# A change to a kernel

A Trainium2 kernel in raw Bass. Each change is traced through the code before it is run; then its result is given, and at the end why.

## The inputs

From the reference program:

~~~python
D_MODEL = 1024
BATCH = 1
SEQ = 512
DEPTH = 1
PLE_DIM = 256
MLA_HEADS = 4
QK_NOPE_DIM = 128
QK_ROPE_DIM = 64
QK_HEAD_DIM = QK_NOPE_DIM + QK_ROPE_DIM
V_HEAD_DIM = 128
Q_LORA_RANK = 256
KV_LORA_RANK = 128
ROPE_THETA = 10000.0
MLA_WIDTH = MLA_HEADS * V_HEAD_DIM
Q_BLOCK = 128
MLSTM_HEADS = 4
MLSTM_HEAD_DIM = 128
MLSTM_WIDTH = MLSTM_HEADS * MLSTM_HEAD_DIM
CONV_WIDTH = 4
CHUNK = 64
D_MIX = MLA_WIDTH + MLSTM_WIDTH
IN_SIZES = (Q_LORA_RANK, KV_LORA_RANK, QK_ROPE_DIM, MLSTM_WIDTH, MLSTM_WIDTH, MLSTM_WIDTH, MLSTM_WIDTH, MLSTM_HEADS, MLSTM_HEADS)
D_IN = sum(IN_SIZES)
D_FF = ((8 * D_MODEL + 3 * 256 - 1) // (3 * 256)) * 256
EPS = 1e-6
DIFF_HEADS = 4
DIFF_HEAD_DIM = 64
DIFF_WIDTH = DIFF_HEADS * 2 * DIFF_HEAD_DIM
FOX_HEADS = 8
FOX_HEAD_DIM = 64
FOX_WIDTH = FOX_HEADS * FOX_HEAD_DIM
MIX_WIDTH = DIFF_WIDTH + FOX_WIDTH
IN_COLS = 3 * DIFF_WIDTH + 3 * FOX_WIDTH + FOX_HEADS
D_FF_2 = 4 * D_MODEL
N_BUCKETS = 32
MAX_DISTANCE = 128
NEG = -1e30
def setup_inputs(seed=0):
    out = dict(first_inputs(seed))
    for name, value in second_inputs(seed + 1).items():
        if name != "x":
            out[name + "_2"] = value
    return out
def setup_inputs(seed=0):
    import zlib
    import numpy as np
    out = dict(_drawn_inputs(seed))
    spreads = {}
    factors = {'q_norm': 4.841,
     'kv_norm': 2.756,
     'conv_b': 14.835,
     'gate_bias_i': 200.0,
     'b_f_2': 48.032,
     'lam_q1_2': 200.0,
     'lam_k1_2': 4.229,
     'lam_q2_2': 120.336,
     'lam_k2_2': 21.592,
     'subln_g_2': 2.743,
     'mlstm_norm': 5.226}
    for name, (base, spread) in spreads.items():
        noise = np.random.default_rng([zlib.crc32(name.encode()), seed]).standard_normal(out[name].shape)
        drawn = base * np.exp(spread * noise) if base else spread * noise
        out[name] = __import__('jax').numpy.asarray(drawn.astype(out[name].dtype))
    for name, factor in factors.items():
        out[name] = (out[name] * factor).astype(out[name].dtype)
    return out
~~~

## The kernel

This version passes the check below. Parts that the changes do not touch are left out, as marked.

~~~python
import math
from contextlib import ExitStack
import numpy as np
import concourse.bass as bass
from concourse import mybir
F32 = mybir.dt.float32
F32R = mybir.dt.float32r
I32 = mybir.dt.int32
ALU = mybir.AluOpType
ACT = mybir.ActivationFunctionType
AXIS_X = mybir.AxisListType.X
P = 128
S = 512
ST = S // P
# ... lines 15 to 19 left out
ML_H, ML_D, ML_W, TAPS = 4, 128, 512, 4
# ... lines 21 to 42 left out
SLAB = 8
# ... lines 44 to 50 left out
GROUP = 4
SLAB0, NSLABS = {}, 0
for _name, _n in PHASES:
    SLAB0[_name] = NSLABS
# ... lines 55 to 74 left out
SPLITS = ([f"mv{t}" for t in range(ST)] + ["r"] + [f"mq{h}" for h in range(4)] + [f"mk{h}" for h in range(4)]
          + ["cq0", "cq1", "ckv", "kpe0", "kpe1", "qpe0", "qpe1"] + [f"v{t}" for t in range(ST)]
          + ["kn0", "qn0", "kn1", "qn1", "kn2", "qn2", "kn3", "qn3", "p0", "p1"]
          + [f"dv{t}" for t in range(ST)] + ["dq0", "dk0"] + [f"bias{h}" for h in range(4)]
          + ["dq1", "dk1", "dq2", "dk2", "dq3", "dk3", "fq0", "fk0", "fq1", "fk1"]
          + [f"fv{t}" for t in range(ST)] + ["ncum", "fq2", "fk2", "fq3", "fk3"])
SPLIT_NO = {name: n for n, name in enumerate(SPLITS)}
# ... lines 82 to 90 stand in the diff
_s = _e = _u = _h = 0
for _name in ATTN:
    SCORE0[_name], EXP0[_name], UNIT0[_name], HEAD0[_name] = _s, _e, _u, _h
    _s += HEADS[_name] * ST * PER_UNIT[_name][0]
    _e += HEADS[_name] * ST * PER_UNIT[_name][1]
    _u += HEADS[_name] * ST
    _h += HEADS[_name]
# ... lines 98 to 111 stand in the diff
def at_head(a, step, lag):
    h = (step - lag) // ST
    return h if step >= lag and (step - lag) % ST == 0 and h < HEADS[a] else None
def first_turn(it):
    return isinstance(it, int) and it == 0
def plan_psum(sem):
    uses, freed = {}, {}
    def use(key, bank, full, free, turns=1, step=0):
        uses[key] = (bank, freed.get(bank), full)
        freed[bank] = (free[0], free[1] + (turns - 1) * step)
    def slab(name, n=0):
        return (sem.slab_used, SLAB0[name] + n + 1)
    def split(name):
        return (sem.operand_lo, SPLIT_NO[name] + 1)
    def stat(name, used, value, bank_of=STAT_BANK):
        n = NORM_NO[name]
        use(("stat", name), bank_of, (sem.stat_ready, n + 1), (sem.root_done, n + 1))
        use(("spread", name), bank_of, (sem.spread_ready, n + 1), (used, value))
    def fill(key):
        if key[:2] in ("kn", "qn"):
            filled = slab({"k": "ukv", "q": "uq"}[key[0]]) if key[2] == "3" else (sem.operand_filled, SPLIT_NO[key] + 1 - SPLIT_NO["kn1"])
# ... lines 133 to 149 stand in the diff
                n = SCORE0[a] + per * u + j
                if a == "ml" and j == 1:
                    free = (sem.gated, u + 1)
                else:
                    free = (sem.exp_done, EXP0[a] + PER_UNIT[a][1] * u + j + 1)
                use(("score", a, u, j), SCORE_BANKS[n % 3], (sem.score_ready, n + 1), free)
            n = UNIT0[a] + u
            use(("pT", a, u), PT_BANKS[n % 2], (sem.pT_ready, n + 1), (sem.pT_lo, n + 1))
# ... lines 158 to 164 stand in the diff
    stat("attn_pre", sem.rstd_copied, 1)
    use("gates1", 4, slab("gates1"), (sem.gate_rows, 2))
    for n, name in enumerate([f"mq{h}" for h in range(4)] + [f"mk{h}" for h in range(4)]):
        use(name, (5, 6, 0, 1, 2, 3, 5, 6)[n], slab(name[:2], int(name[2])), (sem.conv_in, n + 1))
# ... lines 169 to 176 stand in the diff
        use(f"qpe{n}", n, slab("uqpe"), (sem.rope_read, 2 + n // 2))
    for t in range(ST):
        use(f"v{t}", 4 + t, (sem.values_ready, t + 1), split(f"v{t}"))
    use("kn0", 0, (sem.first_head, 1), split("kn0"))
    use("qn0", 1, (sem.first_head, 2), split("qn0"))
    attention("mla")
    for i in range(2):
        use(("out1", i), i, (sem.slab_used, SLAB0["out1"] + i + 1), (sem.sq_done, SQ0["attn_post"] + i + 1), 4, 2)
    stat("attn_post", sem.y_scaled, KD)
    stat("ffn_pre", sem.rstd_copied, 2)
    def glu_free(i):
        return (sem.gate_scaled if i % 2 == 0 else sem.up_scaled, i // 2 + 1)
    for i in range(GROUP):
        use(("first", "glu", i), i, (sem.slab_used, SLAB0["glu"] + GROUP), glu_free(i))
    for i in range(4):
        use(("glu", i), (4, 5, 6, 0)[i], (sem.slab_used, SLAB0["glu"] + i + 1), glu_free(i), KF1 // 2, 2)
    for i in range(2):
        use(("down1", i), i, (sem.slab_used, SLAB0["down1"] + 3 * i + 3), (sem.sq_done, SQ0["ffn_post"] + i + 1), 4, 2)
    stat("ffn_post", sem.y_scaled, 2 * KD)
    for n in range(KD):
        use(f"proj{n}", (2, 3, 4, 5, 6, 0, 1, 2)[n], (sem.slab_used, SLAB0["proj"] + n // 4 + 1), (sem.proj_done, n + 1))
    for i in range(GROUP):
        use(("first", "ple", i), 3 + i, (sem.slab_used, SLAB0["ple"] + GROUP), (sem.ple_sigmoid, i + 1))
    for i in range(2):
        use(("ple", i), i, (sem.slab_used, SLAB0["ple"] + i + 1), (sem.ple_sigmoid, i + 1), 4, 2)
    for t in range(ST):
        use(f"dv{t}", t, slab("dv", 3), split(f"dv{t}"))
    stat("pre_2", sem.rstd_copied, 3)
    for h in range(DF_H):
        use(("bias", h), (4, 5, 6, 4)[h], (sem.bias_ready, h + 1), (sem.bias_row, h + 1))
    for n, name in enumerate(("dq0", "dk0", "dq1")):
        use(name, (5, 6, 4)[n], slab(name), (sem.projected, n + 1))
# ... lines 209 to 231 left out
        self.slab_hi = new("slab_hi")
        self.slab_lo = new("slab_lo")
# ... lines 234 to 262 left out
        self.operand_hi = new("operand_hi")
        self.operand_lo = new("operand_lo")
# ... lines 265 to 271 left out
        self.pT_ready = new("pT_ready")
        self.pT_hi = new("pT_hi")
        self.pT_lo = new("pT_lo")
        self.ctx_ready = new("ctx_ready")
# ... lines 276 to 278 left out
        self.mix_lo = new("mix_lo")
        self.rank_copied = new("rank_copied")
# ... lines 281 to 285 left out
        self.rope_read = new("rope_read")
# ... lines 287 to 298 left out
        self.projected = new("projected")
# ... lines 300 to 318 left out
def build(nc, xT, pT_in, pos_in, cols_in, square_in, onehot_in, relb_in, stream, out):
    scratch = nc.dram_tensor("bias_rows", [DF_H, P, S], F32, kind="Internal").ap()
    with ExitStack() as ctx:
        def sb(name, shape, dt):
            return ctx.enter_context(nc.sbuf_tensor(name, shape, dt))
        h_sb = sb("residual", [P, KD, S], F32)
# ... lines 325 to 331 stand in the diff
        square_r = sb("square_r", [P, 2, P], F32R)
# ... lines 333 to 339 stand in the diff
        sub_gain = sb("sub_gain", [P, 1], F32)
        lam_inv = sb("lam_inv", [P, 1], F32)
        bank = [ctx.enter_context(nc.psum_tensor(f"bank{n}", [P, S], F32)) for n in range(8)]
        ident, mask, ones = square[:, 0], square[:, 1], square[:, 2]
        ident_r, mask_r = square_r[:, 0], square_r[:, 1]
        def t(n):
            return tiles[:, n]
        def ar(n):
            return arena[:, n]
        def col(name, n=0):
            return cols[:, COLS[name] + n:COLS[name] + n + 1]
        sem = Semaphores(lambda name: ctx.enter_context(nc.semaphore(name)))
        uses = plan_psum(sem)
        slab_loaded = [ctx.enter_context(nc.semaphore(f"slab_loaded{n}")) for n in range(2)]
        x_loaded = [ctx.enter_context(nc.semaphore(f"x_loaded{k}")) for k in range(KD)]
        def full(eng, key, it=0, step=0):
            b, _, (filled, value) = uses[key]
            eng.wait_ge(filled, at(value, it, step))
            return bank[b]
        def bias_tile(part, h):
# ... lines 360 to 365 stand in the diff
            if a == "df":
                return (2 * v) % 8
            return v % 4
        def exp_slot(a, v, j):
            if a == "ml":
                return (2 * v) % 4
            if a == "df":
# ... lines 373 to 382 left out
        def _(sp):
# ... lines 384 to 389 left out
            with sp.Fori(1, NSLABS // 2) as it:
                for n in range(2):
                    sp.wait_ge(sem.slab_lo, it * 2 + (n - 1))
                    load(it * 2 + n, n)
            for n in range(NSLABS // 2 * 2, NSLABS):
                sp.wait_ge(sem.slab_lo, n - 1)
# ... lines 396 to 420 left out
        def _(pe):
            def claim(key):
                b, before, _ = uses[key]
# ... lines 424 to 426 left out
            def three(o, ws, xs, first, last):
                pe.matmul(o, ws[0], xs[0], start=first, stop=False)
                pe.matmul(o, ws[0], xs[1], start=False, stop=False)
                return pe.matmul(o, ws[1], xs[0], start=False, stop=last)
            def slab(n, slot, blk, width=P):
                return [w[:, slot, blk * P:blk * P + width] for w in (w_hi, w_lo)]
# ... lines 433 to 442 left out
            def features(key, slot, blk, xs):
                o = claim(key)
                for k, x in enumerate(xs):
                    last = three(o[:, :], slab(0, slot, blk + k), x, k == 0, k == len(xs) - 1)
                return last
            def tokens(key, name, fresh=None):
                for n in range(KD // 2):
                    slot = arrived(name, n)
                    for k in (2 * n, 2 * n + 1):
                        if fresh is not None:
                            u_ready(fresh, k)
                        for i in range(ST):
# ... lines 455 to 457 left out
                            last = three(o[:, :], x, w, k == 0, k == KD - 1)
                    last.then_inc(sem.slab_used, 1)
            def group(keys, name, r):
                for n in range(KD // 2):
                    slot = arrived(name, n)
                    for k in (2 * n, 2 * n + 1):
                        u_ready(r, k)
                        for i, key in enumerate(keys):
                            o = claim(key) if k == 0 else bank[uses[key][0]]
                            last = three(o[:, :], slab(0, slot, (k % 2) * GROUP + i), u(k), k == 0, k == KD - 1)
                    last.then_inc(sem.slab_used, 1)
            def stat(name):
                n = NORM_NO[name]
                o = claim(("stat", name))
                if ADDS[name]:
                    pe.wait_ge(sem.ssum_done, ADD0[name] + ADDS[name])
                else:
                    pe.wait_ge(sem.sq_done, SQ0[name] + 1)
                for i in range(ST):
                    last = pe.matmul(o[:, i:i + 1], t(SSUM)[:, i * P:(i + 1) * P], ones[:, 0:1], start=True, stop=True)
                last.then_inc(sem.stat_ready, 1)
            def spread(name):
                o = claim(("spread", name))
                n = NORM_NO[name]
                pe.wait_ge(sem.rstd_done, n + 1)
                for i in range(ST):
                    last = pe.matmul(o[:, i * P:(i + 1) * P], rstds[:, n, i:i + 1].to_broadcast([P, P]), ident, start=True, stop=True)
                last.then_inc(sem.spread_ready, 1)
            def projection(key):
                features(key, arrived(key), 0, [u(k) for k in range(KD)]).then_inc(sem.slab_used, 1)
            def attention(a, score, values, tail, fill=projection):
# ... lines 489 to 504 stand in the diff
                    v = step - LAG_T
                    if 0 <= v < units:
                        i = v % ST
                        o = claim(("pT", a, v))
                        pe.wait_ge(sem.probs_ready, UNIT0[a] + v + 1)
                        src = PROB + prob_slot(a, v)
# ... lines 511 to 520 stand in the diff
            pe.wait_ge(sem.lambda_product, 1)
            pe.matmul(claim("lambda")[:, 0:2], square[0:DF_D, 2], lam_prod[0:DF_D, :], start=True,
                      stop=True).then_inc(sem.lambda_ready, 1)
            pe.wait_ge(sem.square_cast, 1)
            tokens("mv", "mv", fresh=0)
            stat("attn_pre")
            features("gates1", arrived("gates1"), 0, [u(k) for k in range(KD)]).then_inc(sem.slab_used, 1)
            spread("attn_pre")
            for name in ("mq", "mk"):
                for h in range(ML_H):
                    features(f"{name}{h}", arrived(name, h), 0, [u(k) for k in range(KD)]).then_inc(sem.slab_used, 1)
                    if name == "mk" and h == 0:
                        o = claim("gate_cols")
                        pe.wait_ge(sem.gate_scanned, 1)
                        for n in range(2):
                            for i in range(ST):
                                c = (n * ST + i) * ML_H
                                last = pe.transpose(o[:, c:c + ML_H], tiles[0:ML_H, TMP + n, i * P:(i + 1) * P], square[0:ML_H, 0, 0:ML_H])
                        last.then_inc(sem.gate_cols_ready, 1)
            def ml_score(n, h, i):
                w = (i + 1) * P
                o = claim(("score", "ml", n, 0))
                if i == 0:
                    pe.wait_ge(sem.operand_lo, SPLIT_NO[f"mk{h}"] + 1)
                if n == 0:
                    pe.wait_ge(sem.sel_set, 1)
                sel = arena[0:ML_H, SEL + h // 4, (h % 4) * P:(h % 4 + 1) * P]
                pe.matmul(o[:, 0:w], sel, arena[0:ML_H, ROWS_HI, 0:w], start=True, stop=False)
                pe.matmul(o[:, 0:w], sel, arena[0:ML_H, ROWS_LO, 0:w], start=False, stop=False)
                pe.matmul(o[:, i * P:w], ident_r, mask_r, start=False, stop=True).then_inc(sem.score_ready, 1)
                o = claim(("score", "ml", n, 1))
# ... lines 552 to 559 stand in the diff
            spread("ckv")
            slot = arrived("uqpe")
            pe.wait_ge(sem.operand_lo, SPLIT_NO["cq1"] + 1)
            for n in range(4):
                last = features(f"qpe{n}", slot, 2 * n, [u(0), u(1)])
            last.then_inc(sem.slab_used, 1)
            slot = arrived("ukv")
            pe.wait_ge(sem.operand_lo, SPLIT_NO["ckv"] + 1)
            for i in range(ST):
                x = [part[:, 2, i * P:(i + 1) * P] for part in (u_hi, u_lo)]
                three(claim(f"v{i}")[:, :], x, slab(0, slot, 4, S), True, True).then_inc(sem.values_ready, 1)
# ... lines 571 to 573 left out
            def mla_fill(key):
                h = int(key[2])
                last = features(key, ukv, h, [u(2)]) if key[0] == "k" else features(key, uq, 2 * h, [u(0), u(1)])
                last.then_inc(sem.slab_used if h == MLA_H - 1 else sem.operand_filled, 1)
            def mla_score(n, h, i):
                w = (i + 1) * P
                o = claim(("score", "mla", n, 0))
                if i == 0:
                    pe.wait_ge(sem.operand_lo, SPLIT_NO[f"qn{h}"] + 1)
# ... lines 583 to 588 left out
            def output_projection(name, norm, heads):
                pe.wait_ge(sem.mix_lo, heads)
                def turn(it):
                    for i in range(2):
# ... lines 593 to 597 left out
                        for k in range(KD):
                            last = three(o[:, :], slab(0, slot, k), pair(MIX_HI + k, MIX_LO + k), k == 0, k == KD - 1)
# ... lines 600 to 608 left out
            def glu(it):
                for i in range(4):
# ... lines 611 to 614 left out
                    for k in range(KD):
                        last = three(o[:, :], slab(0, slot, k), u(k), k == 0, k == KD - 1)
# ... lines 617 to 622 left out
            def down1(it):
                for i in range(2):
                    o = None
                    for n in range(3):
# ... lines 627 to 632 left out
                        for k in range(SLAB * n, min(SLAB * n + SLAB, KF1)):
                            if first_turn(it) and i == 0:
                                pe.wait_ge(sem.hidden_lo, k + 1)
                            last = three(o[:, :], slab(0, slot, k % SLAB), pair(k, KF1 + k), k == 0, k == KF1 - 1)
# ... lines 637 to 642 left out
            for n in range(2):
                slot = arrived("proj", n)
                for m in range(4):
                    last = features(f"proj{4 * n + m}", slot, 2 * m, [u(6), u(7)])
# ... lines 647 to 650 left out
            def ple(it):
                for i in range(2):
# ... lines 653 to 657 left out
                    for k in range(KD):
                        last = three(o[:, :], slab(0, slot, k), u(k), k == 0, k == KD - 1)
# ... lines 660 to 708 left out
            for half in range(2):
                first_loop = 0 if half else GROUP // 2
                def up(it, half=half, first_loop=first_loop):
                    for i in range(2):
# ... lines 713 to 717 left out
                        for k in range(KD):
                            last = three(o[:, :], slab(0, slot, k), u(k), k == 0, k == KD - 1)
# ... lines 720 to 725 left out
                def down(it, half=half):
                    for i in range(2):
                        o = None
                        for n in range(2):
                            slot = arrived(f"down_{half}", 2 * i + n, it, 4)
                            if n == 0:
                                key = ("down", half, i)
                                free = sem.half_copied if half == 0 else sem.half_added
# ... lines 734 to 736 left out
                            for k in range(SLAB * n, SLAB * n + SLAB):
                                if first_turn(it) and i == 0:
                                    pe.wait_ge(sem.hidden_lo, KF1 + half * HALF2 + k + 1)
                                last = three(o[:, :], slab(0, slot, k % SLAB), pair(k, HALF2 + k), k == 0, k == HALF2 - 1)
# ... lines 741 to 747 left out
        def _(act):
            def slab_hi(s, it=0, step=0):
                s += 1
                if isinstance(it, int) and at(s, it, step) >= NSLABS:
                    return
                act.wait_ge(slab_loaded[s % 2], at((s // 2 + 1) * 16, it, step // 2 * 16))
                if s >= 2:
                    act.wait_ge(sem.slab_used, at(s - 1, it, step))
                nc.scalar.activation(w_hi[:, s % 2], raw[:, s % 2], ACT.Copy).then_inc(sem.slab_hi, 1)
            def operand_hi(name, dst, src, scale=1.0):
                nc.scalar.activation(dst, src, ACT.Copy, scale=scale).then_inc(sem.operand_hi, 1)
# ... lines 759 to 773 left out
            def pre_hi(r, ready, s, norm=None, gain=None, also=None):
                for k in range(KD):
# ... lines 776 to 778 left out
                    nc.scalar.activation(u_hi[:, k], h_sb[:, k], ACT.Copy, scale=col(gain, k) if gain else 1.0).then_inc(sem.u_hi, 1)
# ... lines 780 to 785 left out
            def rows_of_factors(name):
                nc.scalar.activation(t(RSTD), full(act, ("spread", name))[:, :], ACT.Copy).then_inc(sem.rstd_copied, 1)
# ... lines 788 to 792 left out
            def attention(a, softmax, head, filled=None):
                units = HEADS[a] * ST
                per = PER_UNIT[a][1]
                slots = 4
                for step in range(units + LAG_TAIL):
                    v = step - LAG_EXP
                    if 0 <= v < units:
                        if a != "ml" and v >= slots:
                            act.wait_ge(sem.pT_ready, UNIT0[a] + v - slots + 1)
                        for j in range(per):
                            softmax(v, v // ST, v % ST, j)
                    v = step - LAG_T
                    if 0 <= v < units:
# ... lines 806 to 814 stand in the diff
                        slab_hi(SLAB0[FILLS[a][step]])
                    head(step)
            def softmax_exp(a):
                def run(n, h, i, j):
                    e = EXP0[a] + PER_UNIT[a][1] * n + j
                    w = (i + 1) * P
                    act.wait_ge(sem.negmax_done, e - ML_H * ST + 1)
                    o = bank[uses[("score", a, n, j)][0]]
# ... lines 823 to 835 left out
            nc.scalar.activation(e_row, e_row, ACT.Exp, scale=-1.0).then_inc(sem.act_step, 1)
            act.wait_ge(sem.act_step, 1)
            nc.scalar.activation(l_row, e_row, ACT.Ln, bias=cols[0:ML_H, COLS["one"]:COLS["one"] + 1]).then_inc(sem.gate_log, 1)
# ... lines 839 to 847 left out
            for n in range(8):
# ... lines 849 to 851 left out
                if n >= 2:
                    act.wait_ge(sem.operand_lo, SPLIT_NO["mq0"] + n - 1)
# ... lines 854 to 858 left out
                if n == 5:
# ... lines 860 to 862 left out
                    nc.scalar.activation(exp_m[:, :], o[:, half:2 * half], ACT.Exp, scale=-1.0).then_inc(sem.gate_cols_done, 1)
            convolved(7)
            def ml_filled(key):
                if key == "mo3":
                    for h in range(ML_H):
                        act.wait_ge(sem.gate_in, h + 1)
                        nc.scalar.activation(t(MO + h), t(MO + h), ACT.Sigmoid).then_inc(sem.out_gate, 1)
            def ml_exp(n, h, i, j):
                w = (i + 1) * P
                o = full(act, ("score", "ml", n, 0))
                if n >= 2:
                    act.wait_ge(sem.gated, n - 1)
                nc.scalar.activation(tiles[:, PROB + exp_slot("ml", n, 0), 0:w], o[:, 0:w], ACT.Exp,
                                     bias=neg_m[:, i * ML_H + h:i * ML_H + h + 1]).then_inc(sem.exp_done, 1)
            def normed_head(a, mix, ctx_first):
                def run(step):
# ... lines 879 to 898 stand in the diff
            act.wait_ge(sem.angle_reduced, 1)
# ... lines 900 to 906 stand in the diff
            root("ckv", KV_RANK)
            act.wait_ge(sem.slab_used, SLAB0["kpe"] + 1)
            for n, name in enumerate(("cq0", "cq1", "ckv")):
                act.wait_ge(sem.rank_scaled, n + 1)
                operand_hi(name, u_hi[:, n], t(PROB + n))
            act.wait_ge(sem.rope_added, 1)
            for n in range(2):
                operand_hi(f"kpe{n}", arena[n * ROPE:(n + 1) * ROPE, A_KPE_H], tiles[0:ROPE, TMP])
# ... lines 915 to 930 left out
            def plain_head(a, rows):
                def run(step):
                    h = at_head(a, step, LAG_HEAD)
                    if h is not None:
                        r, tile = rows(h)
                        nc.scalar.activation(arena[r, MIX_HI + tile], full(act, ("ctx", a, h))[r, :], ACT.Copy).then_inc(sem.mix_hi, 1)
# ... lines 937 to 981 left out
            def keep_projection(k):
                for n in range(k + 1 if k else 0, min(k + 2, KD)):
                    act.wait_ge(sem.y_scaled, KD + n + 1)
                    nc.scalar.activation(t(n), full(act, f"proj{n}")[:, :], ACT.Copy).then_inc(sem.proj_done, 1)
            pre_hi(2, lambda k: act.wait_ge(sem.h_done, KD + k + 1), SLAB0["ple"], also=keep_projection)
            def ple(it):
                for i in range(2):
# ... lines 989 to 993 left out
                    nc.scalar.activation(t(TMP + i), o[:, :], ACT.Sigmoid).then_inc(sem.ple_sigmoid, 1)
# ... lines 995 to 997 left out
            slab_hi(SLAB0["dq0"])
            tokens_hi("dv", VH, "pre_2")
            for b in range(DF_H):
                nc.scalar.activation(t(PROB + b), full(act, ("bias", b))[:, :], ACT.Copy).then_inc(sem.bias_row, 1)
            rows_of_factors("pre_2")
            def projected_hi(key):
# ... lines 1004 to 1010 stand in the diff
            slab_hi(SLAB0["dq1"])
            act.wait_ge(sem.bias_loaded, 16)
            for b in range(DF_H):
                operand_hi(f"bias{b}", bias_tile(0, b), tiles[:, MO + b, 0:BIAS_W])
# ... lines 1015 to 1022 left out
            nc.scalar.activation(e_row, e_row, ACT.Exp, scale=-1.0).then_inc(sem.act_step, 1)
# ... lines 1024 to 1078 left out
        def _(dve):
# ... lines 1080 to 1084 left out
            def tt(o, a, b, op):
                return nc.vector.tensor_tensor(o, a, b, op)
            def stt(o, a, s, b, op0, op1, accum_out=None):
                return nc.vector.scalar_tensor_tensor(o, a, s, b, op0, op1, accum_out=accum_out)
            def low(dst, src, hi, scale=1.0):
                if isinstance(scale, float) and scale == 1.0:
                    return tt(dst, src, hi.bitcast(F32), ALU.subtract)
                return stt(dst, src, scale, hi.bitcast(F32), ALU.mult, ALU.subtract)
            def slab_lo(s, it=0, step=0):
                s += 1
                if isinstance(it, int) and at(s, it, step) >= NSLABS:
                    return
                dve.wait_ge(sem.slab_hi, at(s + 1, it, step))
                low(w_lo[:, s % 2], raw[:, s % 2], w_hi[:, s % 2]).then_inc(sem.slab_lo, 1)
            def operand_lo(name, dst, src, hi, scale=1.0):
                dve.wait_ge(sem.operand_hi, SPLIT_NO[name] + 1)
                low(dst, src, hi, scale).then_inc(sem.operand_lo, 1)
# ... lines 1102 to 1140 left out
            def post_norm(name, gain, then=None):
# ... lines 1142 to 1145 left out
                def scaled(k):
                    if k >= 2:
                        dve.wait_ge(sem.h_done, done + k - 1)
                    stt(t(TMP + k % 2), t(k), col(gain, k), factor[:, :], ALU.mult, ALU.mult).then_inc(sem.y_scaled, 1)
                scaled(0)
                for k in range(KD):
# ... lines 1152 to 1154 left out
                    tt(h_sb[:, k], h_sb[:, k], t(TMP + k % 2), ALU.add).then_inc(sem.h_done, 1)
# ... lines 1156 to 1159 left out
            def attention(a, normalise, maxima, head, taken, split=None):
                units = HEADS[a] * ST
                for step in range(units + LAG_TAIL):
                    v = step - LAG_LO
                    if 0 <= v < units:
# ... lines 1165 to 1172 stand in the diff
                    if maxima and step < units:
                        maxima(step)
                    if step - 1 in FILLS[a] and split:
                        split(FILLS[a][step - 1])
                    if step in FILLS[a] and a != "mla":
                        slab_lo(SLAB0[FILLS[a][step]])
# ... lines 1179 to 1241 left out
            tt(r, r, a, ALU.subtract).then_inc(sem.r_done, 1)
            dve.wait_ge(sem.r_done, 1)
            link(nc.vector.tensor_tensor_scan(m, r, r, 0.0, ALU.max, ALU.max))
            tt(bm, m, a, ALU.add).then_inc(sem.gate_scanned, 1)
# ... lines 1246 to 1251 left out
            for n in range(8):
# ... lines 1253 to 1259 left out
                tt(o, z[:, :], t(RSTD), ALU.mult).then_inc(sem.conv_in, 1)
# ... lines 1261 to 1263 left out
                for d in range(1, TAPS):
                    ins = stt(acc[:, d:S], o[:, 0:S - d], col("conv_w", (TAPS - 1 - d) * 8 + n), acc[:, d:S], ALU.mult, ALU.add)
                    if d < TAPS - 1:
                        link(ins)
                ins.then_inc(sem.conv_done, 1)
            convolved(7)
            def rank(key):
# ... lines 1271 to 1280 stand in the diff
                    tt(t(MO + h), z[:, :], t(RSTD), ALU.mult).then_inc(sem.gate_in, 1)
            dve.wait_ge(sem.gate_cols_done, 1)
            def ml_gate(step, units):
                v = step - LAG_NORM
                if not 0 <= v < units:
# ... lines 1286 to 1291 left out
                if v >= 2:
                    dve.wait_ge(sem.pT_ready, UNIT0["ml"] + v - 1)
                p = tiles[:, PROB + prob_slot("ml", v), 0:w]
                stt(p, o[:, 0:w], 1.0, tiles[:, PROB + exp_slot("ml", v, 0), 0:w], ALU.mult, ALU.mult,
                    accum_out=rowsum[:, e:e + 1]).then_inc(sem.gated, 1)
                dve.wait_ge(sem.gated, v + 1)
                den, least, inv = (x[:, c:c + 1] for x, c in ((rowsum, e), (exp_m, i * ML_H + h), (rowinv, e)))
                link(stt(inv, den, -1.0, least, ALU.mult, ALU.max))
                link(tt(inv, inv, den, ALU.max))
                link(nc.vector.reciprocal(inv, inv))
                nc.vector.tensor_scalar(p, p, rowinv[:, e:e + 1], None, ALU.mult).then_inc(sem.probs_ready, 1)
            def mix_low(a, h, r, tile, src):
# ... lines 1304 to 1323 stand in the diff
            link(nc.vector.tensor_copy(turns_, t(POS).bitcast(I32)))
            link(nc.vector.tensor_scalar(ang, turns_, col("inv_freq"), None, ALU.mult))
            magic = 1.5 * 2.0 ** 23
            link(nc.vector.tensor_scalar(turns_, ang, 1.0 / (2.0 * math.pi), magic, ALU.mult, ALU.add))
# ... lines 1328 to 1330 left out
            part3 = 2.0 * math.pi - part1 - part2
            for part in (part1, part2, part3):
                link(stt(ang, turns_, -part, ang, ALU.mult, ALU.add))
            bound = float(np.float32(3.1415925))
# ... lines 1335 to 1342 stand in the diff
            dve.wait_ge(sem.rank_copied, 2)
            for n in range(2):
                stt(t(PROB + n), t(PROB + n), col("q_norm", n), factor[:, :], ALU.mult, ALU.mult).then_inc(sem.rank_scaled, 1)
            dve.wait_ge(sem.rope_tables, 1)
            o = full(dve, "kpe")
            low_rows, high_rows = slice(0, ROPE), slice(ROPE, P)
            link(tt(tiles[low_rows, TMP], o[low_rows, :], tiles[low_rows, COS], ALU.mult))
            tt(tiles[low_rows, TMP + 1], o[high_rows, :], tiles[high_rows, SIN], ALU.mult).then_inc(sem.rope_read, 1)
            dve.wait_ge(sem.rope_read, 1)
            link(tt(tiles[low_rows, TMP], tiles[low_rows, TMP], tiles[low_rows, TMP + 1], ALU.add))
            tt(tiles[low_rows, TMP], tiles[low_rows, TMP], tiles[low_rows, RSTD], ALU.mult).then_inc(sem.rope_added, 1)
            factor = rstd("ckv")
            dve.wait_ge(sem.rank_copied, 3)
            stt(t(PROB + 2), t(PROB + 2), col("kv_norm"), factor[:, :], ALU.mult, ALU.mult).then_inc(sem.rank_scaled, 1)
# ... lines 1357 to 1361 left out
            for n in range(2):
                o, swapped = full(dve, f"qpe{2 * n}"), full(dve, f"qpe{2 * n + 1}")
                dve.wait_ge(sem.operand_lo, SPLIT_NO["qpe0" if n else "kpe1"] + 1)
                link(tt(t(TMP), o[:, :], t(COS), ALU.mult))
                tt(t(TMP + 1), swapped[:, :], t(SIN), ALU.mult).then_inc(sem.rope_read, 1)
                dve.wait_ge(sem.rope_read, 2 + n)
                tt(t(TMP), t(TMP), t(TMP + 1), ALU.add).then_inc(sem.rope_added, 1)
# ... lines 1369 to 1386 left out
                        mix_low(a, h, r, tile, bank[uses[("ctx", a, h)][0]][r, :])
# ... lines 1388 to 1437 left out
            def ple(m):
# ... lines 1439 to 1442 left out
                tt(gate, gate, t(m), ALU.mult).then_inc(sem.ple_scaled, 1)
                dve.wait_ge(sem.ple_scaled, m + 1)
                tt(h_sb[:, m], h_sb[:, m], gate, ALU.add).then_inc(sem.h_done, 1)
# ... lines 1446 to 1448 left out
                pre_lo(k, 3, SLAB0["dv"], "pre_2", "ln_attn_pre_2")
            slab_lo(SLAB0["dq0"])
            tokens_lo("dv", VH, VL, "pre_2")
            have_factors(3)
# ... lines 1453 to 1466 stand in the diff
            projected("dk0")
            projected_lo("dk0")
            slab_lo(SLAB0["dq1"])
            for b in range(DF_H):
                operand_lo(f"bias{b}", bias_tile(1, b), tiles[:, MO + b, 0:BIAS_W], bias_tile(0, b))
            projected("dq1")
            projected_lo("dq1")
            def differential(v, e, w):
                p0, p1 = (tiles[:, PROB + exp_slot("df", v, j), 0:w] for j in range(2))
                link(tt(lam_inv[:, :], rowinv[:, e + 1:e + 2], lam[:, :], ALU.mult))
                link(nc.vector.tensor_scalar(p1, p1, lam_inv[:, 0:1], None, ALU.mult))
                return stt(p0, p0, rowinv[:, e:e + 1], p1, ALU.mult, ALU.subtract)
            def df_head(step):
                h = at_head("df", step, LAG_HEAD)
                if h is not None:
# ... lines 1482 to 1500 stand in the diff
            c = COLS["b_f_2"]
            o = full(dve, "gates2")
            link(tt(f, o[rows, :], tiles[rows, RSTD], ALU.mult))
            nc.vector.tensor_scalar(f, f, cols[rows, c:c + 1], None, ALU.add).then_inc(sem.forget_row, 1)
# ... lines 1505 to 1672 left out
~~~

## The check

Each version is built for the chip and then run in the instruction-level simulator with its race detector on. The run must end, and the outputs must be finite and agree with the reference within bounds. A version can fail by a data race, a semaphore race, a deadlock, NaN or inf, wrong values, a read of memory that it has not written, or a refusal by the build. The simulator fills memory that was never written with NaN and refuses most reads of bytes that still belong to an earlier tile.

## Change 1, to the kernel above

~~~diff
--- before.py
+++ after.py
@@ -82,9 +82,9 @@
 ATTN = ["ml", "mla", "df", "fx"]
 HEADS = {"ml": ML_H, "mla": MLA_H, "df": DF_H, "fx": FX_H}
 PER_UNIT = {"ml": (2, 1), "mla": (1, 1), "df": (2, 2), "fx": (1, 1)}
-FILLS = {"ml": {0: "mo0", 1: "mo1", 2: "mo2", 3: "mo3", 16: "cq0", 20: "cq1"},
+FILLS = {"ml": {0: "mo0", 1: "mo1", 2: "mo2", 3: "mo3", 16: "cq0", 17: "cq1", 18: "ckv", 19: "kpe"},
          "mla": {0: "kn1", 1: "qn1", 3: "kn2", 4: "qn2", 6: "kn3", 7: "qn3"},
-         "df": {0: "dk1", 1: "dq2", 2: "dk2", 3: "dq3", 4: "dk3", 5: "fq0", 6: "fk0", 8: "fq1", 12: "fk1"},
+         "df": {0: "dk1", 1: "dq2", 2: "dk2", 3: "dq3", 4: "dk3", 5: "fq0", 6: "fk0", 8: "fq1", 9: "fk1"},
          "fx": {0: "fq2", 1: "fk2", 2: "fq3", 3: "fk3"}}
 PROJECTED = ["dq0", "dk0", "dq1", "dk1", "dq2", "dk2", "dq3", "dk3", "fq0", "fk0", "fq1", "fk1", "fq2", "fk2", "fq3", "fk3"]
 SCORE0, EXP0, UNIT0, HEAD0 = {}, {}, {}, {}
@@ -98,14 +98,14 @@
 NEXP = _e
 LAG_EXP, LAG_NORM, LAG_T, LAG_LO, LAG_PV = 1, 2, 3, 4, 5
 LAG_HEAD = LAG_PV + ST
-LAG_TAIL = LAG_HEAD
+LAG_TAIL = LAG_HEAD + 2
+PAIR_START, PAIR_COLS = (0, 3 * P), 11 * P
 MIX_HI, MIX_LO, SET = 0, 8, 16
 QH, QL, KH, KL, VH, VL, ROWS_HI, ROWS_LO, SEL, BIAS = (SET + n for n in (0, 4, 8, 12, 16, 20, 24, 25, 26, 24))
 A_QPE_H, A_QPE_L, A_KH, A_KL, A_KPE_H, A_KPE_L, A_VH, A_VL = (SET + n for n in (8, 10, 12, 16, 20, 21, 22, 26))
 ARENA = SET + 30
-PROB, MO, TMP, SSUM, SQ, SPARE, RSTD, NTILES = 0, 4, 8, 10, 11, 13, 14, 15
+PROB, MO, TMP, SSUM, SQ, RSTD, NTILES = 0, 4, 8, 10, 11, 13, 14
 COS, SIN, POS = 4, 5, 6
-Z_SLOTS = (TMP, SPARE)
 GEMM_BANKS, SCORE_BANKS, PT_BANKS, CTX_BANKS, STAT_BANK = (0, 1, 2, 3), (0, 1, 2), (3, 4), (5, 6), 7
 def at(n, it, per):
     return it * per + n
@@ -133,17 +133,15 @@
             use(key, STAT_BANK, filled, split(key))
         elif key[:2] == "mo":
             use(key, STAT_BANK, slab(key), (sem.gate_in, int(key[2]) + 1))
-        elif key[:2] == "cq":
-            use(key, STAT_BANK, slab(key), (sem.rank_copied, int(key[2]) + 1))
         else:
             use(key, STAT_BANK, slab(key), (sem.projected, PROJECTED.index(key) + 1))
     def attention(a, tail=None):
         per, _ = PER_UNIT[a]
         for step in range(HEADS[a] * ST + LAG_TAIL):
-            if tail and at_head(a, step, LAG_HEAD) is not None:
-                h = at_head(a, step, LAG_HEAD)
+            if tail and at_head(a, step, LAG_HEAD + 1) is not None:
+                h = at_head(a, step, LAG_HEAD + 1)
                 stat(f"{a}{h}", sem.head_normed, tail + h)
-            if step in FILLS[a]:
+            if step in FILLS[a] and step < HEADS[a] * ST:
                 fill(FILLS[a][step])
         for u in range(HEADS[a] * ST):
             for j in range(per):
@@ -158,7 +156,7 @@
             if u % ST == ST - 1:
                 n = HEAD0[a] + u // ST
                 free = {"ml": (sem.sq_done, SQ0.get(f"ml{u // ST}", 0) + 1), "df": (sem.ctx_scaled, u // ST + 1)}
-                use(("ctx", a, u // ST), CTX_BANKS[n % 2], (sem.ctx_ready, UNIT0[a] + u + 1), free.get(a, (sem.mix_lo, n + 1)))
+                use(("ctx", a, u // ST), CTX_BANKS[n % 2], (sem.ctx_ready, (UNIT0[a] + u + 1) // 2), free.get(a, (sem.mix_lo, n + 1)))
     use("lambda", 0, (sem.lambda_ready, 1), (sem.lambda_exp, 1))
     for t in range(ST):
         use(f"mv{t}", t, slab("mv", 3), split(f"mv{t}"))
@@ -169,8 +167,9 @@
         if n == 4:
             use("gate_cols", 4, (sem.gate_cols_ready, 1), (sem.gate_cols_done, 1))
     attention("ml", 1)
-    use("ckv", 2, slab("ckv"), (sem.rank_copied, 3))
-    use("kpe", 3, slab("kpe"), (sem.rope_read, 1))
+    for n, name in enumerate(("cq0", "cq1", "ckv")):
+        use(name, n, slab(name), (sem.rank_copied, n + 1))
+    use("kpe", 0, slab("kpe"), (sem.rope_read, 1))
     stat("cq", sem.rank_scaled, 2)
     stat("ckv", sem.rank_scaled, 3, 6)
     for n in range(4):
@@ -325,7 +324,7 @@
         u_hi, u_lo = sb("u_hi", [P, KD, S], F32R), sb("u_lo", [P, KD, S], F32R)
         arena = sb("arena", [P, ARENA, S], F32R)
         tiles = sb("tiles", [P, NTILES, S], F32)
-        probsT = sb("probsT", [P, 2, 2, S], F32R)
+        probsT = sb("probsT", [P, 2, PAIR_COLS], F32R)
         raw = sb("raw_slab", [P, 2, SLAB * P], F32)
         w_hi, w_lo = sb("w_hi", [P, 2, SLAB * P], F32R), sb("w_lo", [P, 2, SLAB * P], F32R)
         square = sb("square", [P, 3, P], F32)
@@ -333,7 +332,7 @@
         cols = sb("cols", [P, NCOLS], F32)
         negmax = sb("negmax", [P, NEXP], F32)
         rowsum = sb("rowsum", [P, NEXP], F32)
-        rowinv = sb("rowinv", [P, NEXP], F32)
+        rowinv = negmax
         roots, rstds = sb("roots", [P, len(NORMS), ST], F32), sb("rstds", [P, len(NORMS), ST], F32)
         neg_m, exp_m = sb("neg_m", [P, ML_H * ST], F32), sb("exp_m", [P, ML_H * ST], F32)
         lam_prod, lam_exp, lam = sb("lam_prod", [P, 2], F32), sb("lam_exp", [P, 2], F32), sb("lam", [P, 1], F32)
@@ -360,6 +359,15 @@
             flat = arena[:, BIAS:BIAS + 6].rearrange("p t n -> p (t n)")
             at_ = (part * DF_H + h) * BIAS_W
             return flat[:, at_:at_ + BIAS_W]
+        def transposed(part, i):
+            start, n = PAIR_START[i // 2], i // 2 * 2 + 2
+            if i == 0:
+                return probsT[:, part, 0:P].rearrange("p (j q) -> p j q", q=P)
+            if i == 1:
+                return probsT[:, part, P:3 * P].rearrange("p (j q) -> p j q", q=P)
+            return probsT[:, part, start:start + n * 2 * P].rearrange("p (j q) -> p j q", q=2 * P)[:, 0:i + 1, i % 2 * P:(i % 2 + 1) * P]
+        def by_key_tile(o, w):
+            return o[:, 0:w].rearrange("p (j q) -> p j q", q=P)
         def prob_slot(a, v):
             if a == "ml":
                 return (2 * v + 1) % 4
@@ -489,16 +497,31 @@
                 units = HEADS[a] * ST
                 for step in range(units + LAG_TAIL):
                     v = step - LAG_PV
-                    if 0 <= v < units:
+                    if 0 <= v < units and v % 2:
                         h, i = v // ST, v % ST
                         b, before, _ = uses[("ctx", a, h)]
-                        if i == 0 and before:
+                        if i == 1 and before:
                             pe.wait_ge(*before)
-                        n = UNIT0[a] + v
-                        pe.wait_ge(sem.pT_lo, n + 1)
-                        for j in range(i + 1):
-                            x = [probsT[:, n % 2, part, j * P:(j + 1) * P] for part in range(2)]
-                            last = three(bank[b][:, i * P:(i + 1) * P], values(h, j), x, j == 0, j == i)
+                        pe.wait_ge(sem.pT_lo, UNIT0[a] + v + 1)
+                        both, alone = bank[b][:, (i - 1) * P:(i + 1) * P], bank[b][:, i * P:(i + 1) * P]
+                        for j in (0, i, *range(1, i)):
+                            c = PAIR_START[i // 2] + j * 2 * P
+                            w = values(h, j)
+                            if j == i:
+                                c += P if i > 1 else 0
+                                x = [probsT[:, part, c:c + P] for part in range(2)]
+                                three(alone, w, x, False, False)
+                            else:
+                                x = [probsT[:, part, c:c + 2 * P] for part in range(2)]
+                                pe.matmul(both, w[0], x[0], start=j == 0, stop=False)
+                            if j == 0:
+                                first_w, first_x = w, x
+                                continue
+                            if j < i:
+                                pe.matmul(both, w[0], x[1], start=False, stop=False)
+                                pe.matmul(both, w[1], x[0], start=False, stop=False)
+                        pe.matmul(both, first_w[0], first_x[1], start=False, stop=False)
+                        last = pe.matmul(both, first_w[1], first_x[0], start=False, stop=True)
                         last.then_inc(sem.ctx_ready, 1)
                     if step < units:
                         score(step, step // ST, step % ST)
@@ -511,10 +534,10 @@
                         for j in range(i + 1):
                             last = pe.transpose(o[:, j * P:(j + 1) * P], tiles[:, src, j * P:(j + 1) * P], ident)
                         last.then_inc(sem.pT_ready, 1)
-                    if tail and at_head(a, step, LAG_HEAD) is not None:
-                        stat(f"{a}{at_head(a, step, LAG_HEAD)}")
                     if tail and at_head(a, step, LAG_HEAD + 1) is not None:
-                        spread(f"{a}{at_head(a, step, LAG_HEAD + 1)}")
+                        stat(f"{a}{at_head(a, step, LAG_HEAD + 1)}")
+                    if tail and at_head(a, step, LAG_HEAD + 3) is not None:
+                        spread(f"{a}{at_head(a, step, LAG_HEAD + 3)}")
                     if step in FILLS[a]:
                         fill(FILLS[a][step])
             pe.wait_ge(sem.square_loaded, 16)
@@ -552,8 +575,6 @@
                 three(o[:, 0:w], pair(QH + h, QL + h, cols_=slice(i * P, w)), pair(KH + h, KL + h, cols_=slice(0, w)),
                       True, True).then_inc(sem.score_ready, 1)
             attention("ml", ml_score, lambda h, j: pair(VH + j, VL + j, cols_=slice(h * P, (h + 1) * P)), True)
-            projection("ckv")
-            projection("kpe")
             stat("cq")
             stat("ckv")
             spread("cq")
@@ -806,9 +827,9 @@
                         n = UNIT0[a] + v
                         w = (v % ST + 1) * P
                         o = full(act, ("pT", a, v))
-                        if n >= 2:
-                            act.wait_ge(sem.ctx_ready, n - 1)
-                        nc.scalar.activation(probsT[:, n % 2, 0, 0:w], o[:, 0:w], ACT.Copy).then_inc(sem.pT_hi, 1)
+                        if n >= 4:
+                            act.wait_ge(sem.ctx_ready, n // 2 - 1)
+                        nc.scalar.activation(transposed(0, v % ST), by_key_tile(o, w), ACT.Copy).then_inc(sem.pT_hi, 1)
                     if step - 1 in FILLS[a]:
                         filled(FILLS[a][step - 1])
                     if step in FILLS[a] and a != "mla":
@@ -879,20 +900,21 @@
                     h = at_head(a, step, LAG_HEAD)
                     if h is not None:
                         ctx_first(h)
+                    h = at_head(a, step, LAG_HEAD + 1)
+                    if h is not None:
                         root(f"{a}{h}", P, "eps" if a == "ml" else "eps_down")
-                    h = at_head(a, step, LAG_HEAD + 2)
+                    h = at_head(a, step, LAG_HEAD + 4)
                     if h is not None:
                         act.wait_ge(sem.head_normed, (0 if a == "ml" else ML_H) + h + 1)
                         nc.scalar.activation(ar(MIX_HI + mix + h), t(TMP + 1), ACT.Copy).then_inc(sem.mix_hi, 1)
                 return run
             def ml_ctx(h):
                 o = full(act, ("ctx", "ml", h))
-                if h:
-                    act.wait_ge(sem.mix_lo, HEAD0["ml"] + h)
+                if h >= 2:
+                    act.wait_ge(sem.mix_lo, HEAD0["ml"] + h - 1)
                 nc.scalar.activation(t(SQ + h % 2), o[:, :], ACT.Copy)
                 square_into(f"ml{h}", 0, o[:, :])
             attention("ml", ml_exp, normed_head("ml", 4, ml_ctx), ml_filled)
-            slab_hi(SLAB0["ckv"])
             for n in range(2):
                 act.wait_ge(sem.rank_copied, n + 1)
                 square_into("cq", n, t(PROB + n))
@@ -900,7 +922,6 @@
             nc.scalar.activation(t(SIN), t(POS), ACT.Sin, scale=col("sign"))
             act.wait_ge(sem.angle_abs, 1)
             nc.scalar.activation(t(COS), t(POS + 1), ACT.Sin, scale=-1.0, bias=col("half_pi")).then_inc(sem.rope_tables, 1)
-            slab_hi(SLAB0["kpe"])
             root("cq", Q_RANK)
             act.wait_ge(sem.rank_copied, 3)
             square_into("ckv", 0, t(PROB + 2))
@@ -1004,7 +1025,7 @@
                 n, h = PROJECTED.index(key), int(key[2])
                 scale = {"dq": DF_SCALE, "fq": FX_SCALE}.get(key[:2], 1.0)
                 act.wait_ge(sem.projected, n + 1)
-                operand_hi(key, ar((QH if key[1] == "q" else KH) + h), t(Z_SLOTS[n % 2]), scale)
+                operand_hi(key, ar((QH if key[1] == "q" else KH) + h), t(TMP), scale)
             projected_hi("dq0")
             slab_hi(SLAB0["dk0"])
             projected_hi("dk0")
@@ -1165,8 +1186,8 @@
                         n = UNIT0[a] + v
                         w = (v % ST + 1) * P
                         dve.wait_ge(sem.pT_hi, n + 1)
-                        low(probsT[:, n % 2, 1, 0:w], bank[uses[("pT", a, v)][0]][:, 0:w],
-                            probsT[:, n % 2, 0, 0:w]).then_inc(sem.pT_lo, 1)
+                        low(transposed(1, v % ST), by_key_tile(bank[uses[("pT", a, v)][0]], w),
+                            transposed(0, v % ST)).then_inc(sem.pT_lo, 1)
                     normalise(step, units)
                     if step - 1 in FILLS[a] and taken:
                         taken(FILLS[a][step - 1])
@@ -1271,10 +1292,10 @@
                 n = ("cq0", "cq1", "ckv").index(key)
                 tt(t(PROB + n), full(dve, key)[:, :], t(RSTD), ALU.mult).then_inc(sem.rank_copied, 1)
             def ml_taken(key):
-                if key[:2] == "cq":
-                    dve.wait_ge(sem.pT_ready, UNIT0["ml"] + ML_H * ST - (0 if key == "cq1" else 1))
+                if key[0] == "c":
+                    dve.wait_ge(sem.pT_ready, UNIT0["ml"] + ML_H * ST - (key == "cq0"))
                     rank(key)
-                else:
+                elif key[0] == "m":
                     h = int(key[2])
                     z = full(dve, key)
                     dve.wait_ge(sem.operand_lo, SPLIT_NO["mk3"] + 1)
@@ -1304,20 +1325,19 @@
                 dve.wait_ge(sem.mix_hi, HEAD0[a] + h + 1)
                 low(arena[r, MIX_LO + tile], src, arena[r, MIX_HI + tile]).then_inc(sem.mix_lo, 1)
             def ml_head(step):
-                h = at_head("ml", step, LAG_HEAD + 1)
+                h = at_head("ml", step, LAG_HEAD + 2)
                 if h is not None:
                     inverse_root(f"ml{h}")
-                h = at_head("ml", step, LAG_HEAD + 2)
+                h = at_head("ml", step, LAG_HEAD + 3)
                 if h is not None:
                     factor = rstd(f"ml{h}")
                     link(stt(t(TMP), t(SQ + h % 2), col("mlstm_norm", h), factor[:, :], ALU.mult, ALU.mult))
                     dve.wait_ge(sem.out_gate, h + 1)
                     tt(t(TMP + 1), t(TMP), t(MO + h), ALU.mult).then_inc(sem.head_normed, 1)
-                h = at_head("ml", step, LAG_HEAD + 3)
+                h = at_head("ml", step, LAG_HEAD + 4)
                 if h is not None:
                     mix_low("ml", h, slice(0, P), 4 + h, t(TMP + 1))
             attention("ml", ml_gate, None, ml_head, ml_taken)
-            slab_lo(SLAB0["ckv"])
             add_square("cq", 1)
             dve.wait_ge(sem.pos_loaded, 16)
             ang, turns_ = t(POS), t(POS + 1)
@@ -1335,8 +1355,6 @@
             nc.vector.tensor_scalar(ang, ang, bound, -bound, ALU.min, ALU.max).then_inc(sem.angle_reduced, 1)
             dve.wait_ge(sem.angle_reduced, 1)
             stt(turns_, ang, -1.0, ang, ALU.mult, ALU.max).then_inc(sem.angle_abs, 1)
-            rank("ckv")
-            slab_lo(SLAB0["kpe"])
             inverse_root("cq")
             inverse_root("ckv")
             factor = rstd("cq")
@@ -1453,14 +1471,14 @@
             def projected(key):
                 n = PROJECTED.index(key)
                 o = full(dve, key)
-                if n >= 2:
-                    dve.wait_ge(sem.operand_lo, SPLIT_NO[PROJECTED[n - 2]] + 1)
-                tt(t(Z_SLOTS[n % 2]), o[:, :], t(RSTD), ALU.mult).then_inc(sem.projected, 1)
+                if n:
+                    dve.wait_ge(sem.operand_lo, SPLIT_NO[PROJECTED[n - 1]] + 1)
+                tt(t(TMP), o[:, :], t(RSTD), ALU.mult).then_inc(sem.projected, 1)
             def projected_lo(key):
                 n, h = PROJECTED.index(key), int(key[2])
                 scale = {"dq": DF_SCALE, "fq": FX_SCALE}.get(key[:2], 1.0)
                 hi, lo = (QH, QL) if key[1] == "q" else (KH, KL)
-                operand_lo(key, ar(lo + h), t(Z_SLOTS[n % 2]), ar(hi + h), scale)
+                operand_lo(key, ar(lo + h), t(TMP), ar(hi + h), scale)
             projected("dq0")
             projected_lo("dq0")
             slab_lo(SLAB0["dk0"])
@@ -1482,19 +1500,19 @@
                     o = full(dve, ("ctx", "df", h))
                     link(nc.vector.tensor_scalar(t(SQ + h % 2), o[:, :], DOWN, CLAMP, ALU.mult, ALU.min))
                     nc.vector.tensor_scalar(t(SQ + h % 2), t(SQ + h % 2), -CLAMP, None, ALU.max).then_inc(sem.ctx_scaled, 1)
-                h = at_head("df", step, LAG_HEAD + 1)
+                h = at_head("df", step, LAG_HEAD + 2)
                 if h is not None:
                     inverse_root(f"df{h}")
-                h = at_head("df", step, LAG_HEAD + 2)
+                h = at_head("df", step, LAG_HEAD + 3)
                 if h is not None:
                     factor = rstd(f"df{h}")
                     stt(t(TMP + 1), t(SQ + h % 2), sub_gain[:, 0:1], factor[:, :], ALU.mult, ALU.mult).then_inc(sem.head_normed, 1)
-                h = at_head("df", step, LAG_HEAD + 3)
+                h = at_head("df", step, LAG_HEAD + 4)
                 if h is not None:
                     mix_low("df", h, slice(0, P), h, t(TMP + 1))
             attention("df", softmax("df", differential), row_maxima("df"), df_head, projected, projected_lo)
             slab_lo(SLAB0["gates2"])
-            dve.wait_ge(sem.ctx_ready, UNIT0["fx"])
+            dve.wait_ge(sem.ctx_ready, UNIT0["fx"] // 2)
             set_selectors()
             rows = slice(0, FX_H)
             a, l, f, zero = tiles[rows, PROB + 1], tiles[rows, PROB + 2], tiles[rows, PROB + 3], tiles[rows, SQ]
~~~

### Trace

1. The diff, hunk by hunk.
 - Constants: ml fills at 16..19 become cq0, cq1, ckv, kpe; df `fk1` moves from 12 to 9; `LAG_TAIL` becomes 11; `SPARE` and `Z_SLOTS` go; RSTD is tile 13, `NTILES` 14.
 - PSUM plan: tail stats move to `LAG_HEAD + 1`; cq0, cq1, ckv take banks 0, 1, 2 and kpe bank 0; `ctx_ready` counts pairs.
 - SBUF: `probsT` becomes [P, 2, 11P]; `rowinv = negmax`; helpers `transposed`, `by_key_tile`.
 - PE: values matmuls cover two query tiles; stat at +1, spread at +3; the ckv and kpe projections leave the tail.
 - ACT: probsT guard, root at +1, mix_hi at +4, `ml_ctx` guard, two `slab_hi` calls removed, TMP in `projected_hi`.
 - DVE: strided `low`, `ml_taken`, head stages at +2, +3, +4, `rank("ckv")` and two `slab_lo` calls removed, single TMP, `ctx_ready` wait of `UNIT0["fx"] // 2`.

2. Does the probsT layout agree between writer and reader? `transposed` puts i=0 in [0,P) and i=1 in [P,3P). For i=2 and i=3, 8P columns start at 3P, with key tile j at 3P+2jP and i=3 offset by P. The reader at i=1 takes [0,2P) for j=0 and [2P,3P) for j=1. At i=3 it takes [3P,5P), then j=3 at 3P+6P+P=10P, then [5P,7P) and [7P,9P). The unwritten [9P,10P) is never read, and 11P is the exact end. The shapes match `by_key_tile`: 1, 2, 3 or 4 blocks of P.

3. Are the accumulation flags right? `start=j == 0` covers both 128-column tiles, so bits are set on 256 columns. The diagonal `three(alone, w, x, False, False)` then adds. The two deferred products of j=0 come last, and the final one has `stop=True` over both tiles. Each j<i receives three products, as does j=i. By the Trainium skill's PSUM page, `first_mm` clears bits over the bank and not data. Pair 1's start at columns 2P..4P therefore leaves pair 0's finished sums intact, and the two pairs are never open together. This closes.

4. Is probsT rewritten too early? ACT waits `ctx_ready >= n // 2 - 1`. For n=4 the value is 1, so units 0 and 1 are done. For n=5 it is again 1, which covers unit 1. For n=18 it is 8, so units 0..15 are done. The previous owner is always n-4. DVE writes the low part only after `pT_hi`, which inherits that wait. Can this lock? The pair holding n-4 is issued on PE no later than step n+2, before transpose n at step n+3, and needs `pT_lo` from earlier steps only. No cycle.

5. `ctx_ready` for head h is `(UNIT0[a] + u + 1) // 2`: 2 for ml0, 8 for ml3. The DVE wait before fx is 48//2=24, exactly all df pairs. PE waits for the context bank at i == 1, its first write for the head. Any `ctx_ready` wait in left-out lines cannot be judged.

6. Tail schedule for ml head h: ctx on ACT at 4h+9; stat and root at 4h+10; inverse root at 4h+11; spread and normalise at 4h+12; mix hi and lo at 4h+13. For h=3 the last is step 25, and the loop ends at 26. At step 4h+13 ACT runs `ctx_first(h+1)` before mix_hi(h). The `ml_ctx` wait for head h+1 is `mix_lo` of h, meaning heads up to h-1, finished by DVE at 4h+9. The old wait would have locked here; the new one does not.

7. Does that weaker wait expose SQ or SSUM? SQ + h%2 was last read for head h-2, whose `mix_lo` is awaited. SSUM for h-1 is read by PE's stat; ACT runs root(h-1) at 4h+6 before square h at 4h+9. The body of `root` is left out, but root reads the stat matmul's bank, so it must wait for `stat_ready`, and that wait puts ACT's later square after PE's read of SSUM. TMP+1 is rewritten only after the previous mix_low.

8. Bank 7: do fills fall between a stat and its spread? ml stats are at 10, 14, 18, 22, and its bank 7 fills are only mo0..mo3. df fills end at 9 and stat df0 is at 10; leaving `fk1` at 12 would have broken the plan. Planned order and issue order agree.

9. ml fills. cq0 at PE step 16 claims bank 0, last used by score 30, freed by exp at ACT step 16. cq1 at 17 claims bank 1, score 31, freed by gated 16 at DVE step 17, which needs `pT_ready` 14 from PE step 16. ckv at 18 claims bank 2, score 29, gated 15. kpe at 19 claims bank 0 after `rank_copied` 1. DVE takes cq0 at step 17 with `pT_ready` 15, issued at PE step 17 before the cq1 fill; cq1 waits for 16, issued at step 18. So PROB+1 is free of unit 14. PROB+2 held exp 15, already read by gated 16, and PROB+3 is untouched.

10. Slabs: the calls at 16..19 load one slab ahead, in the order formerly spread over loop and tail. At step 17 slab ckv needs cq0 used, PE step 16; at 19 the next slab needs ckv used, PE step 18. `ml_taken("kpe")` falls through both branches, and kpe is read later by rope.

11. kpe now finishes before the last ml values matmul at PE step 20. Does `slab_used >= SLAB0["kpe"] + 1` then free VL, where A_KPE_H lives, too soon? ACT has passed `full(act, ("ctx", "ml", 3))` at step 21, so all ml values matmuls are complete. DVE's low part follows `operand_hi`. Closed by that ACT wait.

12. df `fk1` earlier: it overwrites KH+1, holding dk1, which scores read at steps 4..7. The write follows the step 9 projection on PE, and matmuls complete in order. fq1 at step 8 is likewise past them. Single TMP: `projected` waits `operand_lo` of the previous key, which implies ACT read it; df heads write only TMP+1.

13. `rowinv = negmax`: ml columns 0..15 have no maxima. Elsewhere column e is the exp's bias, and the reciprocal needs that exp's row sum, so it follows the bias read. The exact wait is in left-out lines.

14. Space per partition: residual 16384, u 32768, arena 46·2048=94208, tiles 28672, probsT 11264, raw 8192, w 16384, square 1536, square_r 1024, negmax and rowsum 768, neg_m and exp_m 128, lam and scalar tiles 28. The sum is 211356. roots and rstds take 32 bytes per norm, about 576 for 18 norms, giving 211932. The limit is about 212,800, leaving about 900 bytes for `cols`, or about 220 columns. `NCOLS` is left out; growth is 3072-2048-384=640 bytes. The visible gains and conv taps suggest well under 220, but padding keeps this a real risk.

15. Operands: `by_key_tile` reads PSUM on ACT and DVE; outputs go to SBUF with partition in dim 0. `both` has 256 columns in one bank. All legal.

16. No failure follows from the printed lines. The riskiest new access is the paired read of probsT against its rewrite, closed by `act.wait_ge(sem.ctx_ready, n // 2 - 1)`. What remains is the narrow SBUF margin and unseen `ctx_ready` or tile users. The forecast is a pass.

Verdict before the run: it passes the check (chance of passing: 84 in 100).

### Result

The version passed the check.

## Why change 1 passed

A near version deadlocked:

~~~text
DeadlockException: Deadlock detected!
simulate(): machine quiescent with 22 timeline(s) still parked — deadlock:
  core 0 I-111: parked on SemWait { wait: SyncWait { sync_type: semaphore, id: 147, ant_name: Some("mix_lo"), wait_mode: sem_ge_imm, wait_value: Some(4), wait_reg: None }, receive_overhead_ns: 8 }
  core 0 I-5452: parked on SemWait { wait: SyncWait { sync_type: semaphore, id: 147, ant_name: Some("mix_lo"), wait_mode: sem_ge_imm, wait_value: Some(1), wait_reg: None }, receive_overhead_ns: 8 }
[cut]
~~~

From that version to this one:

~~~diff
--- before.py
+++ after.py
@@ -911,6 +911,6 @@
             def ml_ctx(h):
                 o = full(act, ("ctx", "ml", h))
-                if h:
-                    act.wait_ge(sem.mix_lo, HEAD0["ml"] + h)
+                if h >= 2:
+                    act.wait_ge(sem.mix_lo, HEAD0["ml"] + h - 1)
                 nc.scalar.activation(t(SQ + h % 2), o[:, :], ACT.Copy)
                 square_into(f"ml{h}", 0, o[:, :])
~~~

The easiest place to break is the order inside `normed_head`. At step 13 ACT first calls `ctx_first(1)`. It issues the copy that increments `mix_hi` for head 0 only afterwards, because 13 - (`LAG_HEAD + 4`) is 0.

DVE's `mix_low` for head 0 waits for that `mix_hi`. If `ml_ctx(1)` waits for `mix_lo` to reach `HEAD0["ml"] + 1` = 1, ACT waits for DVE, and DVE waits for a copy that stands later on ACT's own queue. The near version did this. The message names no engine, but in the printed lines only `ml_ctx(1)` waits for `mix_lo` >= 1. The wait at 4 needs all four ml heads and stands in lines that are left out.

The passing code has `if h >= 2` and `HEAD0["ml"] + h - 1`. Head 1 makes no `mix_lo` wait. Head 2, at step 17, waits for 1, which DVE gives at step 13; head 3, at step 21, waits for 2, given at step 17.

The weaker wait still protects the data. `t(SQ + h % 2)` alternates, so head h overwrites what head h-2 left, and `mix_lo` >= h-1 covers that head.

The deciding rule comes from the code: a wait must be met by increments that neither stand behind it on the same queue nor wait, through another engine, for something that stands behind it there. The message confirms the stall.

On a chip. No chip run of this version is shown, and a pass in the simulator leaves that open.

The trace in hindsight. The forecast was right. Step 6 decided it: it placed `ctx_first(h+1)` before `mix_hi(h)` at step 4h+13 and said "The old wait would have locked here", which the near run confirms. Step 7 showed that the weaker wait still covers the SQ tile.

Step 8 is false in "leaving `fk1` at 12 would have broken the plan". In the new code PE at step 12 issues `spread` for df0 before `fill`, and the plan puts the df0 stat and spread, at 10, before a fill at 12, so the bank 7 orders agree.

Step 14 guessed 18 norms and lacked `NCOLS`; the pass settles that the allocation fits. Steps 5, 7 and 13 leaned in part on left-out lines: other `ctx_ready` waits, the body of `root`, and the wait before the `rowinv` write.

To carry over. When pipeline stages of successive heads are shifted so that they meet in one step, write out the issue order within that step on each engine, and check that no buffer-reuse wait needs an increment whose cause is issued later on the same queue.
